# A change to a kernel

A Trainium2 kernel in raw Bass. Each change is traced through the code before it is run; then its result is given, and at the end why.

## The inputs

From the reference program:

~~~python
D_MODEL = 1024
BATCH = 1
SEQ = 256
DEPTH = 2
CHUNK = 64
N_META = 16
N_PAD = CHUNK - N_META
N_MIXERS = 2
RMS_EPS = 1e-6
L2_EPS = 1e-6
GDN_QK_HEADS = 8
GDN_V_HEADS = 16
GDN_HEAD_DIM = 128
GDN_CONV = 4
GDN_KEY_DIM = GDN_QK_HEADS * GDN_HEAD_DIM
GDN_VAL_DIM = GDN_V_HEADS * GDN_HEAD_DIM
GDN_QKV_DIM = 2 * GDN_KEY_DIM + GDN_VAL_DIM
GDN_IN = GDN_QKV_DIM + GDN_VAL_DIM + 2 * GDN_V_HEADS
ML_HEADS = 4
ML_QK_DIM = 128
ML_V_DIM = 256
ML_GATE_CAP = 15.0
ML_QK_TOT = ML_HEADS * ML_QK_DIM
ML_V_TOT = ML_HEADS * ML_V_DIM
ML_IN = 2 * ML_QK_TOT + 2 * ML_V_TOT + 2 * ML_HEADS
FFN_DIM = 2816
FFN_CONV = 3
N_GDN_LAYERS = (DEPTH + 1) // 2
N_ML_LAYERS = DEPTH // 2
CONV_WIDTH = 512
CONV_K = 3
SWA_HEADS = 8
SWA_KV_HEADS = 2
SWA_HEAD_DIM = 64
WINDOW = 128
SWA_BLOCK = 128
GLA_HEADS = 4
GLA_DK = 64
GLA_DV = 128
GLA_GATE_RANK = 16
GLA_GATE_TAU = 16.0
GLA_CHUNK = 64
MLA_HEADS = 4
MLA_Q_RANK = 256
MLA_KV_RANK = 128
MLA_NOPE = 64
MLA_ROPE = 32
MLA_V = 128
MLA_BLOCK = 128
def setup_inputs(seed=0):
    out = dict(first_inputs(seed))
    for name, value in second_inputs(seed + 1).items():
        if name != "x":
            out[name + "_2"] = value
    return out
def setup_inputs(seed=0):
    import zlib
    import numpy as np
    out = dict(_drawn_inputs(seed))
    spreads = {}
    factors = {'ev_sinks_2': 8.0,
     'od_gla_w_gate_2': 3.784,
     'od_gla_b_gate_2': 8.0,
     'od_gla_norm_g_2': 8.0,
     'od_mla_q_norm_g_2': 8.0,
     'od_mla_kv_norm_g_2': 8.0}
    for name, (base, spread) in spreads.items():
        noise = np.random.default_rng([zlib.crc32(name.encode()), seed]).standard_normal(out[name].shape)
        drawn = base * np.exp(spread * noise) if base else spread * noise
        out[name] = __import__('jax').numpy.asarray(drawn.astype(out[name].dtype))
    for name, factor in factors.items():
        out[name] = (out[name] * factor).astype(out[name].dtype)
    return out
~~~

## The kernel

This version passes the check below. Parts that the changes do not touch are left out, as marked.

~~~python
from contextlib import ExitStack
import numpy as np
import concourse.bass as bass
from concourse import mybir
from concourse.alu_op_type import AluOpType as ALU
F32 = mybir.dt.float32
F32R = mybir.dt.float32r
ACT = mybir.ActivationFunctionType
AX = mybir.AxisListType.X
P = 128
D = 1024
KC = D // P
N_META, SEQ = 16, 256
T1 = N_META + SEQ
# ... lines 15 to 18 left out
GK, GV, GD = 8, 16, 128
CHUNKS = ((0, T1 % P), (T1 % P, P), (T1 % P + P, P))
NCH, HEAD_T = len(CHUNKS), T1 % P
LEVELS = [1 << s for s in range(1, HEAD_T.bit_length() - 1)]
NF = NCH - 1
GROWS = 48
MH, MV = 4, 256
# ... lines 26 to 36 left out
WORK = 6720
# ... lines 38 to 46 left out
    def mark(self, name):
        self.seen += 1
        base, turns = self.loop or (0, 1)
        self.table[name] = (base, self.seen, turns)
        return self.sem, 1
    def repeat(self, turns):
        return _Repeat(self, turns)
    def at(self, name, i=None):
        if not self.counted and name not in self.table:
            return self.sem, 1
        base, seen, turns = self.table[name]
        per_turn = self.table.get(("per turn", base), 0)
        if i is None:
            return self.sem, base + (turns - 1) * per_turn + seen
        return self.sem, i * per_turn + (base + seen)
# ... lines 62 to 223 left out
def build(nc, stream, params, consts, mla, hs_in, out, table):
    ctx = ExitStack()
    def sb(name, shape):
        return ctx.enter_context(nc.sbuf_tensor(name, shape, F32))
    def sem(name):
        return ctx.enter_context(nc.semaphore(name))
    def shared(name, shape, other, other_shape):
        with nc.sbuf_tensor(name, shape, F32) as first:
            pass
        return first, ctx.enter_context(nc.sbuf_tensor(other, other_shape, F32R))
# ... lines 234 to 242 left out
    rs, rsr = shared("rs", [P, 2, T1], "rsr", [P, 2, T1])
    egr = ctx.enter_context(nc.sbuf_tensor("egr", [P, T1], F32R))
    pickr = ctx.enter_context(nc.sbuf_tensor("pickr", [P, 16], F32R))
# ... lines 246 to 248 left out
    tabs = sb("tabs", [P, NCH * GROWS + 6 * NCH * GV])
# ... lines 250 to 252 left out
    work = sb("work", [P, WORK])
    bank = [ctx.enter_context(nc.psum_tensor(f"bank{i}", [P, 512], F32)) for i in range(8)]
    def pv(name, k=0, n=1, rows=P):
        lo = AT[name][0] + k
        return par[0:rows, lo:lo + n]
    def cn(name, rows=P, lo=0, cols=None):
        a, b = CAT[name]
        return con[0:rows, a + lo:a + lo + cols if cols else b]
    ones, ident = cn("ones"), cn("ident")
    PLAIN = range(FIRST_BLOCK["gdn_in"] + 2 * GK + GV + AHEAD, FIRST_BLOCK["gdn_out"])
# ... lines 263 to 276 left out
    def S(phase, engine):
        key = f"{phase}_{engine}"
        if key not in steps:
            steps[key] = Steps(sem(key), table, key)
        return steps[key]
# ... lines 282 to 321 left out
    def split_all(engine, split, phase, lo=0, count=None):
# ... lines 323 to 338 left out
        mm = nc.tensor.matmul
# ... lines 340 to 398 left out
        def rows(k, i=None, ms=range(8), done=True):
# ... lines 400 to 428 left out
    def pe_sum(pe, name, g, src, T):
        pe.wait_ge(bank_free, g + 1)
        for m in range(KC):
            pe.wait_ge(*S("norm", "act").at(f"{name}_{m}"))
            last = nc.tensor.matmul(bank[g % 8][:, 0:T], ones, src(m), start=(m == 0), stop=(m == KC - 1))
        last.then_inc(*S("norm", "pe").mark(name))
    def act_scale(act, name, g, dst, T, count, eps, lo=0, meanwhile=lambda: None):
# ... lines 436 to 440 left out
    def first_pe(pe, name, g):
        own = head_v[:, 0:P]
        pe.wait_ge(*S("init", "pool").at("ones"))
# ... lines 444 to 453 left out
    def first_act(act, name, g):
# ... lines 455 to 457 left out
        act_scale(act, name, g, rs[:, 0, :], T1, D, eps_1)
# ... lines 459 to 461 left out
    def first_dve(dve, name, row):
# ... lines 463 to 468 left out
        for m in range(KC):
            nc.vector.scalar_tensor_tensor(y[:, m, :], hs[:, m, :], pv("norm_w", row * KC + m), rs[:, 0, :],
# ... lines 471 to 494 left out
    def keep_clock(pe, g, n, lo=0, t=0):
# ... lines 496 to 498 left out
    def sums_pe(pe, name, src, g, parts, T, lo=0):
        for m, first, last_one in parts:
# ... lines 501 to 504 left out
            last = nc.tensor.matmul(bank[g % 8][:, lo:T], ones, ap, start=first, stop=last_one)
# ... lines 506 to 508 left out
        lo = POST_FIRST[name]
# ... lines 510 to 515 left out
    def post_act(act, name, g, phase):
        lo = POST_FIRST[name]
# ... lines 518 to 522 left out
        nc.scalar.activation(rs[:, 1, lo:T1], bank[g % 8][:, lo:T1], ACT.Ln, bias=eps_1, scale=1.0 / D).then_inc(*S("norm", "act").mark(f"{name}_ln"))
        act.wait_ge(*S("norm", "act").at(f"{name}_ln"))
        nc.scalar.activation(rs[:, 1, lo:T1], rs[:, 1, lo:T1], ACT.Exp, scale=-0.5).then_inc(*S("norm", "act").mark(f"{name}_scale"))
    def post_dve(dve, name, g, row, split):
        v, lo = S("norm", "dve"), POST_FIRST[name]
# ... lines 528 to 541 left out
    def add_y(dve, name, m):
        v, t = S("norm", "dve"), slice(POST_FIRST[name], T1)
        g, row = banked[name]
        if m < IN_BANK:
            nc.vector.tensor_tensor(y[:, m, t], y[:, m, t], rs[:, 1, t], ALU.mult).then_inc(*v.mark(f"{name}_y{m}"))
        else:
            nc.vector.scalar_tensor_tensor(y[:, m, t], bank[(g - 8 + m) % 8][:, t], pv("norm_w", row * KC + m), rs[:, 1, t], ALU.mult, ALU.mult
# ... lines 549 to 553 left out
    def pair_sum(dve, name, m, T, lo=0):
# ... lines 555 to 557 left out
    def four_sum(dve, name, m, T, lo=0):
# ... lines 559 to 562 left out
    def fours_in_wave(pe, name, g, T, lo=0):
# ... lines 564 to 590 left out
    def next_act(act, post, name, row, g, phase):
# ... lines 592 to 598 left out
        act_scale(act, name, g, rs[:, 0, t], T1, D, eps_1, t.start, lambda: split_hi(act, fifth(phase)))
# ... lines 600 to 616 left out
    def conv_first(steps_, tag, tiles, taps, a, lo=0):
# ... lines 618 to 622 left out
    def conv_rest(dve, steps_, first, tag, tiles, i, taps, lo=0):
# ... lines 624 to 690 left out
    def ffn_dve(dve, f, g0):
        st, a_, b0 = S("ffn", "dve"), S("ffn", "act"), FIRST_BLOCK[f"up{f}"]
        T = T1 if f < 2 else T2
        dve.wait_ge(*S("norm", "act").at(f"pre{2 * f + 1}_scale" if f < 2 else f"ln{2 * f - 4}v_scale"))
        def pair(j, i, base):
            t, ii = base + 2 * j, 0 if i is None else i
            tiles = ffn_tiles(f, g0, j, i, base)
            def scaled(a):
                dve.wait_ge(block_used, ii * 8 + (b0 + t + a + 1))
                u = tiles[a][0][:, FFN_FIRST[f]:T]
                nc.vector.tensor_tensor(u, u, rs[:, 0, FFN_FIRST[f]:T], ALU.mult).then_inc(*st.mark(f"u{f}_{base}_{j}{a}"))
# ... lines 702 to 750 left out
    at = lambda ap, c: ap[:, CHUNKS[c][0]:CHUNKS[c][0] + CHUNKS[c][1]]
    wk = lambda lo, n: work[:, lo:lo + n]
    flat = lambda ap: ap.rearrange("p a b -> p (a b)")
    over = lambda ap, n: ap.unsqueeze(1).to_broadcast([ap.shape[0], n, ap.shape[1]])
    alone = lambda ap, n: ap.unsqueeze(2).to_broadcast([ap.shape[0], ap.shape[1], n])
    pairs_of = lambda ap, n: ap.rearrange("p (a t) -> p a t", t=n)
    FULL = slice(HEAD_T, T1)
    NB = GV * NF
    row_x, row_t = work[0:GROWS, 0:T1], work[0:GROWS, T1:2 * T1]
    eg_row, rk_row = work[0:GROWS, 4096:4096 + T1], work[0:GROWS, 4096 + T1:4096 + 2 * T1]
    ssq_row = work[0:GK, 6400:6400 + T1]
    o_row = work[0:GROWS, 6000:6000 + T1]
# ... lines 763 to 779 left out
    el0 = tabs[:, NCH * GROWS + 5 * NCH * GV:NCH * GROWS + 5 * NCH * GV + 2]
# ... lines 781 to 783 left out
    state = pairs_of(flat(xf[:, :, :])[:, 0:GV * P], P)
    qd_pair = lambda k: pairs_of(flat(xf[:, :, :])[:, 2048 + k % 4 * 512:2560 + k % 4 * 512], 256)
    d_buf, v_buf = ([flat(mix[:, :, :])[:, 768 * s + 256 * i:768 * s + 256 * i + 256] for i in range(3)] for s in range(2))
    vd_buf = [flat(mix[:, :, :])[:, 1536 + 256 * i:1792 + 256 * i] for i in range(2)]
    o_sq = [wk(4096 + T1 * i, T1) for i in range(7)]
    tok = tabs[:, 0:NCH * GROWS].rearrange("p (c r) -> p c r", r=GROWS)
    G_tok, bias, el, eG, gt = (tabs[:, NCH * GROWS + n * NCH * GV:NCH * GROWS + (n + 1) * NCH * GV] for n in range(5))
# ... lines 791 to 797 stand in the diff
    ORDER = [(k, c) for g in range(2) for c in (1, 2) for k in range(4 * g, 4 * g + 4)]
    NSTEP = len(ORDER)
    B_OUT = (2, 3, 4, 5, 6, 7, 0, 1)
    B_Y64 = ((2, 5), (7, 1))
    def gates_pe(pe, name, g, cols, base, width, T, rhs, ready):
        w = pv(base, 0, KC * width).rearrange("p (k n) -> p k n", k=KC)
        for n, (lo, m) in enumerate(cols):
# ... lines 805 to 810 left out
    def gdn_gates_act(act):
        g, a_ = G["gdn_g"], S("gdn", "act")
        A = nc.scalar.activation
        rows = lambda name: pv(name, rows=GROWS)
        act.wait_ge(*S("gates", "pe").at("gdn0"))
        A(row_x, bank[g % 8][0:GROWS, 0:T1], ACT.Identity, bias=rows("gdn_dt"), scale=rows("gdn_sign")).then_inc(bank_free, 1)
        act.wait_ge(bank_free, 8 + g + 1)
        A(row_t, row_x, ACT.Abs).then_inc(*a_.mark("abs"))
        A(rows("gdn_a_log"), rows("gdn_a_log"), ACT.Exp).then_inc(*a_.mark("ea"))
        act.wait_ge(*a_.at("abs"))
        A(row_t, row_t, ACT.Exp, scale=-1.0).then_inc(*a_.mark("e"))
        act.wait_ge(*a_.at("e"))
# ... lines 823 to 829 stand in the diff
        nc.vector.scalar_tensor_tensor(row_t, row_x, 0.0, row_t, ALU.max, ALU.add).then_inc(*v.mark("sp"))
        dve.wait_ge(*v.at("sp"))
        nc.vector.tensor_scalar(row_t, row_t, pv("gdn_a_log", rows=GROWS), -1.0, ALU.mult, ALU.mult).then_inc(*v.mark("rows"))
# ... lines 833 to 838 stand in the diff
            nc.gpsimd.tensor_tensor(dst, big[:, t, :], big[:, t, :], ALU.mult).then_inc(*pl.mark(f"sq{t}"))
    def gdn_in_tiles(j, i):
        lo = AT["gdn_conv"][0]
        W = par[:, lo:lo + 128].rearrange("p (t k) -> p t k", k=4)
# ... lines 843 to 864 left out
    Z0 = FIRST_BLOCK["gdn_in"] + 2 * GK + GV
    def z_pe(pe, j):
# ... lines 867 to 870 left out
        elif j == 1:
            pe.wait_ge(*S("gdn", "dve").at(f"kn{GK - 1}"))
        else:
            pe.wait_ge(*S("gdn", "act").at(f"z{j - 2}"))
# ... lines 875 to 884 left out
    def z_out_act(act, j):
        act.wait_ge(block_used, Z0 + j + 1)
        nc.scalar.activation(big[:, 32 + j, :], bank[3 + j % 2][:, 0:T1], ACT.Copy).then_inc(*S("gdn", "act").mark(f"z{j}"))
    def gdn_pe(pe):
        m, v, a_, pl = S("gdn", "pe"), S("gdn", "dve"), S("gdn", "act"), S("gdn", "pool")
        mm, tr = nc.tensor.matmul, nc.tensor.transpose
# ... lines 891 to 893 left out
        for c in range(NCH):
            last = tr(bank[6][:, c * GROWS:(c + 1) * GROWS], row_t[:, first(c)], ident[0:GROWS, 0:GROWS])
        last.then_inc(*m.mark("tok"))
        for k in range(GK):
            pe.wait_ge(*pl.at(f"sq{GK + k}"))
            last = mm(bank[7][0:GROWS, 0:T1], strip(k), sq[:, k, :], start=(k == 0), stop=(k == GK - 1))
        last.then_inc(*m.mark("ssk"))
# ... lines 901 to 912 stand in the diff
                last = mm(bank[0][0:GROWS, 0:T1], strip(k), mix[:, k, :], start=(k == 0), stop=(k == GK - 1))
            if k == GK - 1:
                last.then_inc(*m.mark("ssq"))
# ... lines 916 to 922 stand in the diff
            key_scale(k)
        query_squares(range(3, GK))
        for k in range(3, 6):
            key_scale(k)
        pe.wait_ge(*v.at("c_tmp"))
        pe.wait_ge(*a_.at("gt"))
        def transposed0(l):
            pe.wait_ge(*(v.at(f"U0_{l - 1}") if l else pl.at("cU")))
            for g in range(2):
                last = tr(bank[2][:, 256 + g * P:384 + g * P], U0[:, g * P:(g + 1) * P], ident)
# ... lines 933 to 943 left out
        def v_tokens(g):
            if g > 1:
                pe.wait_ge(*a_.at(f"vt{g - 2}"))
# ... lines 947 to 949 left out
            for a in range(2):
                for c in (1, 2):
                    last = tr(bank[KB[g % 2]][:, a * 256 + (c - 1) * P:a * 256 + c * P], at(big[:, 16 + 2 * g + a, :], c), ident)
            last.then_inc(*m.mark(f"vt{g}"))
        for k in range(GK):
# ... lines 955 to 965 left out
                pe.wait_ge(*a_.at(f"D{k - 2}"))
            if k == 0:
                pe.wait_ge(*a_.at("ssq"))
                pe.wait_ge(*v.at("g_row"))
# ... lines 970 to 976 stand in the diff
            for c in (1, 2):
                last = tr(bank[5][:, (c - 1) * P:c * P], at(kn, c), ident)
            last.then_inc(*m.mark(f"kt{k}"))
            if k == 0:
                key_scale(6)
                key_scale(7)
            if k == 1:
                pe.wait_ge(*pl.at("kn0"))
                mm(bank[2][:, 256:384], kn0, kn0, start=True, stop=True)
                mm(bank[2][:, 384:512], kn0, big[:, 0:8, 0:HEAD_T], start=True, stop=True).then_inc(*m.mark("ckk"))
            if k == 2:
                pe.wait_ge(*v.at("st"))
                pe.wait_ge(*a_.at("ckk"))
                mm(bank[2][:, 256:258], cn("later"), st[:, 0:2], start=True, stop=True).then_inc(*m.mark("cH"))
            if k == 3:
                pe.wait_ge(*pl.at("later1"))
                pe.wait_ge(*a_.at("el0"))
                for g in range(2):
                    last = mm(bank[2][:, 256 + g * P:384 + g * P], later_g[:, g * P:(g + 1) * P], cn("until"), start=True, stop=True)
                last.then_inc(*m.mark("cE"))
            if k == 4:
                z_pe(pe, 1)
                pe.wait_ge(*a_.at("cD"))
                tr(bank[2][:, 256:384], kn0, ident).then_inc(*m.mark("ckst"))
            if k == 5:
                pe.wait_ge(*a_.at("kst"))
                pe.wait_ge(*pl.at("v0"))
                for g in range(2):
                    last = tr(bank[2][:, 256 + g * P:384 + g * P], v0[:, g * P:(g + 1) * P], ident)
# ... lines 1006 to 1102 left out
        def prior(n):
# ... lines 1104 to 1111 left out
            mm(bank[n % 2][:, 0:256], at(big[:, 8 + k, :], c), flat(state[:, 2 * k:2 * k + 2, :]), start=True, stop=True).then_inc(*m.mark(f"P{n}"))
            if c == 1:
                if n:
                    pe.wait_ge(*v.at(f"qd{n - 1 if n != 8 else 3}"))
# ... lines 1116 to 1122 stand in the diff
            if n < 2:
                pe.wait_ge(*a_.at("u64_0"))
                pe.wait_ge(*v.at("u64_0"))
            if n == 1:
# ... lines 1127 to 1157 left out
        def squares(g, heads):
            for h in heads:
                pe.wait_ge(*a_.at(f"sq{h}"))
                last = mm(bank[7][0:GROWS, 0:T1], strip(h), o_sq[h % 7], start=False, stop=(h % 8 == 7))
                last.then_inc(*m.mark(f"ss{h}"))
        def first_square(g):
            if g:
# ... lines 1165 to 1171 stand in the diff
                prior(n)
            for h in ROWS_FIRST.get(n, ()):
                row(h)
            if 1 <= n <= NSTEP:
# ... lines 1176 to 1190 left out
    ROW_BANK = {5: 0, 6: 1, **{h: (7, 0, 1)[(h - 8) % 3] for h in range(8, 16)}}
    row_bank = lambda h: ROW_BANK.get(h, 6)
    def gdn_row_pe(pe, h):
        v, a_ = S("gdn", "dve"), S("gdn", "act")
        pe.wait_ge(*v.at(f"ro{h // 8}"))
# ... lines 1196 to 1202 stand in the diff
    def gdn_banks_read(pe, b):
        v, a_ = S("gdn", "dve"), S("gdn", "act")
        pe.wait_ge(*{2: a_.at("v14"), 3: a_.at("v15"), 4: v.at("o14"), 5: v.at("o15"), 6: v.at("f7"), 7: v.at("f14"),
                     0: v.at("f15"), 1: v.at("f13")}[b])
    def gdn_act(act):
        m, v, a_, pl = S("gdn", "pe"), S("gdn", "dve"), S("gdn", "act"), S("gdn", "pool")
        A = nc.scalar.activation
        act.wait_ge(*m.at("tok"))
        A(tabs[:, 0:NCH * GROWS], bank[6][:, 0:NCH * GROWS], ACT.Copy).then_inc(*a_.mark("tok"))
        act.wait_ge(*m.at("ssk"))
        A(rk_row, bank[7][0:GROWS, 0:T1], ACT.Ln, bias=con_eps[0:GROWS, 0:1]).then_inc(*a_.mark("rk_ln"))
        act.wait_ge(*a_.at("rk_ln"))
        A(rk_row, rk_row, ACT.Exp, scale=-0.5).then_inc(*a_.mark("rk"))
        act.wait_ge(*a_.at("rk"))
        A(rk_r, rk_row, ACT.Copy).then_inc(*a_.mark("rk_hi"))
        act.wait_ge(*m.at("sums"))
        A(g_row, bank[1][0:GROWS, 0:T1], ACT.Copy).then_inc(*a_.mark("g_hi"))
        A(eg_row, bank[1][0:GROWS, 0:T1], ACT.Exp).then_inc(*a_.mark("eg"))
# ... lines 1221 to 1224 left out
        A(ssq_row, bank[0][0:GK, 0:T1], ACT.Copy).then_inc(*a_.mark("ssq"))
        act.wait_ge(*a_.at("eg"))
        A(egr[0:GROWS, :], eg_row, ACT.Copy).then_inc(*a_.mark("eg_hi"))
# ... lines 1228 to 1232 left out
        def v_tokens(g):
            act.wait_ge(*m.at(f"vt{g}"))
            A(big[:, 16 + 2 * g:18 + 2 * g, FULL], pairs_of(bank[KB[g % 2]][:, :], 256), ACT.Copy).then_inc(*a_.mark(f"vt{g}"))
        for k in range(GK):
# ... lines 1237 to 1260 left out
            if k == 4:
                z_out_act(act, 1)
                act.wait_ge(*m.at("ckst"))
                for s in range(2):
                    A(kst[s], bank[2][:, 256:384], ACT.Copy, scale=cn("parity", P, s, 1)).then_inc(*a_.mark("kst" if s else "ksta"))
# ... lines 1266 to 1293 left out
        A(big[:, 16:32, 0:HEAD_T].rearrange("p (k g) i -> p g k i", g=2), bank[2][:, CB].rearrange("p (g k i) -> p g k i", g=2, k=GK),
# ... lines 1295 to 1327 left out
        def row_scale(g):
            ro = (g_row, rk_r)[g]
# ... lines 1330 to 1332 left out
            A(o_row, bank[7][0:GROWS, 0:T1], ACT.Ln, scale=1.0 / GD, bias=con_eps[0:GROWS, 1:2]).then_inc(*a_.mark(f"ln{g}"))
# ... lines 1334 to 1368 left out
    def gdn_hi(act, k):
        act.wait_ge(*S("gdn", "pe").at(f"P{NSTEP - 1}"))
        act.wait_ge(*S("gdn", "dve").at(f"f{k}"))
# ... lines 1372 to 1377 left out
    def gdn_dve(dve):
        m, v, a_, pl = S("gdn", "pe"), S("gdn", "dve"), S("gdn", "act"), S("gdn", "pool")
        tt, ts, stt = nc.vector.tensor_tensor, nc.vector.tensor_scalar, nc.vector.scalar_tensor_tensor
        dve.wait_ge(*a_.at("rk_hi"))
        tt(rk_r[32:48], rk_row[32:48], rk_r[32:48].bitcast(F32), ALU.subtract).then_inc(*v.mark("rk"))
        def key_scaled(k):
            dve.wait_ge(*m.at(f"rb{k}"))
            tt(big[:, 8 + k, :], big[:, 8 + k, :], bank[RB[k % len(RB)]][:, 0:T1], ALU.mult).then_inc(*v.mark(f"kn{k}"))
# ... lines 1386 to 1388 left out
        tt(g_row[32:48], bank[1][32:48, 0:T1], g_row[32:48].bitcast(F32), ALU.subtract).then_inc(*v.mark("g_row"))
# ... lines 1390 to 1392 left out
        by_c = lambda t: t.rearrange("p (c h) -> p c h", c=NCH)
        tt(by_c(bias), tok[:, :, GV:2 * GV], by_c(G_tok), ALU.subtract).then_inc(*v.mark("bias"))
        dve.wait_ge(*v.at("bias"))
        tt(el, bank[6][:, 192:240], bias, ALU.add).then_inc(*v.mark("ela"))
        tt(c_tmp.rearrange("p (t k g) -> p t k g", t=2, g=2), bank[6][:, 240:272].rearrange("p (t k g) -> p t k g", t=2, g=2),
           cn("khead").unsqueeze(1).unsqueeze(3).to_broadcast([P, 2, GK, 2]), ALU.mult).then_inc(*v.mark("c_tmp"))
        dve.wait_ge(*v.at("c_tmp"))
        nc.vector.reduce_sum(st.rearrange("p (t g) -> p t g", t=2), c_tmp.rearrange("p (t k g) -> p t g k", t=2, g=2), axis=AX).then_inc(*v.mark("st"))
        for k in range(3, GK):
            key_scaled(k)
        dve.wait_ge(*a_.at("eg_hi"))
        tt(egr[32:48, :], eg_row[32:48], egr[32:48, :].bitcast(F32), ALU.subtract).then_inc(*v.mark("eg"))
        dve.wait_ge(*a_.at("eG"))
        ts(eG, eG, -1.0, None, ALU.mult).then_inc(*v.mark("eG"))
        def below0(l):
            dve.wait_ge(*m.at(f"cX{l}"))
            tt(pairs_of(X0, P), pairs_of(bank[2][:, CB], P), over(cn("levels", P, l * P, P), 2), ALU.mult).then_inc(*v.mark(f"X0_{l}"))
# ... lines 1410 to 1412 left out
        for k in range(GK):
# ... lines 1414 to 1417 left out
        dve.wait_ge(*v.at(f"A{GK - 1}"))
# ... lines 1419 to 1473 left out
        for n in range(NSTEP + 3):
            if n < NSTEP:
# ... lines 1476 to 1483 left out
                if c == 1:
# ... lines 1485 to 1487 left out
                    tt(qd_pair(k), over(big[:, k, FULL], 2), pairs_of(bank[7][:, :], 256), ALU.mult).then_inc(*v.mark(f"qd{n}"))
            for h in ROWS_FIRST.get(n, ()):
                gdn_scaled(dve, h, row_bank(h))
            if 1 <= n <= NSTEP and ORDER[n - 1][1] == 1:
# ... lines 1492 to 1495 left out
                tt(pairs_of(vd_buf[(n - 1) % 2][:, :], P), pairs_of(v_buf[(n - 1) % 3][:, :], P),
                   alone(el[:, GV + 2 * k:GV + 2 * k + 2], P), ALU.mult).then_inc(*v.mark(f"vd{n - 1}"))
# ... lines 1498 to 1510 left out
            if n == 13:
                dve.wait_ge(*a_.at("ro0"))
                tt(g_row[32:48], o_row[32:48], g_row[32:48].bitcast(F32), ALU.subtract).then_inc(*v.mark("ro0"))
            for h in ROWS_LAST.get(n, ()):
                gdn_scaled(dve, h, row_bank(h))
# ... lines 1516 to 1518 left out
        tt(rk_r[32:48], o_row[32:48], rk_r[32:48].bitcast(F32), ALU.subtract).then_inc(*v.mark("ro1"))
        for h in range(8, 16):
            gdn_scaled(dve, h, row_bank(h))
    def gdn_scaled(dve, h, b):
        dve.wait_ge(*S("gdn", "pe").at(f"r{h}"))
        dve.wait_ge(*S("gdn", "pool").at(f"x{h}"))
        nc.vector.scalar_tensor_tensor(big[:, 32 + h, :], bank[b][:, 0:T1], pv("gdn_norm"), big[:, 32 + h, :], ALU.mult, ALU.mult
                                       ).then_inc(*S("gdn", "dve").mark(f"f{h}"))
# ... lines 1527 to 1534 left out
    def gdn_pool(pool):
        m, v, a_, pl = S("gdn", "pe"), S("gdn", "dve"), S("gdn", "act"), S("gdn", "pool")
        tt = nc.gpsimd.tensor_tensor
        pool.wait_ge(conv_taken, 8 + CONV0["gdn_in"] + 32)
        nc.gpsimd.memset(u_lane, 0.0).then_inc(*pl.mark("clear"))
        pool.wait_ge(*pl.at("clear"))
        nc.gpsimd.memset(wk(5120, 1024)[:, 0:1024:33], 1.0).then_inc(*pl.mark("eye"))
        nc.gpsimd.tensor_copy(v0.rearrange("p (g k i) -> p g k i", g=2, k=GK),
                              big[:, 16:32, 0:HEAD_T].rearrange("p (k g) i -> p g k i", g=2)).then_inc(*pl.mark("v0"))
        pool.wait_ge(*v.at(f"kn{GK - 1}"))
        nc.gpsimd.tensor_copy(kn0.rearrange("p (k i) -> p k i", k=GK), big[:, 8:16, 0:HEAD_T]).then_inc(*pl.mark("kn0"))
        pool.wait_ge(*v.at("st"))
        for g in range(2):
            tt(later_g[:, g * P:(g + 1) * P], cn("later"), st[:, g:g + 1].to_broadcast([P, P]), ALU.mult).then_inc(*pl.mark(f"later{g}"))
        for k in range(GK):
# ... lines 1550 to 1556 left out
            if k == 4:
                pool.wait_ge(*a_.at("cD"))
                pool.wait_ge(block_used, Z0 + 1)
                tt(pairs_of(D0, P), pairs_of(D0, P), over(cn("until"), 2), ALU.mult).then_inc(*pl.mark("cD"))
# ... lines 1561 to 1564 left out
                tt(pairs_of(U0, P), pairs_of(A0, P), over(cn("level0_t"), 2), ALU.mult).then_inc(*pl.mark("u0"))
                pool.wait_ge(*pl.at("u0"))
                tt(pairs_of(U0, P), over(ident, 2), pairs_of(U0, P), ALU.subtract).then_inc(*pl.mark("cU"))
        pool.wait_ge(*v.at(f"A{GK - 1}"))
        pool.wait_ge(*pl.at(f"att{GK - 1}"))
# ... lines 1570 to 1579 left out
    OFF = (0, T1, T1 + 144)
    r4 = lambda n: work[0:MH, n * T1:(n + 1) * T1]
    f_row, i_row, s_row, t4_row, bsum_row, cmax_row, m_row, c_row = (r4(n) for n in range(8))
    c_tok = work[:, 2180:2192]
    zbuf, pbuf = work[:, 2200:2632], [work[:, 2640:3072], work[:, 5992:6424]]
    em = [work[:, 3080:3352], work[:, 5720:5992]]
    rden = work[:, 3360:3632]
    vt = work[:, 3640:4408].rearrange("p (b d) -> p b d", b=3)
    n_sq = [work[:, 5176 + s * T1:5176 + (s + 1) * T1] for s in range(2)]
    d_sq = work[:, 6424:6424 + T1]
    ML_FIRST = 13
    _b = lambda n: bank[(G["ml_in"] + n) % 8]
    ML_A, ML_B, ML_C, ML_D, ML_E, ML_F = (_b(n) for n in (5, 6, 7, 10, 11, 12))
    ml_bank = lambda t: _b(t) if t < ML_FIRST else _b(8 + (t - ML_FIRST) % 2)
    VB = [(ML_D, ML_E)] + [(ML_A, ML_B)] * (MH - 1)
    def ml_gates_act(act, split):
        g, s, v = G["ml_in"], S("ml", "act"), S("ml", "dve")
        A = nc.scalar.activation
# ... lines 1598 to 1600 left out
        A(i_row, bank[g % 8][0:MH, 0:T1], ACT.Copy).then_inc(*s.mark("row_i"))
        A(f_row, bank[g % 8][32:32 + MH, 0:T1], ACT.Copy).then_inc(bank_free, 1)
        split(2)
        act.wait_ge(*v.at("row_f"))
        A(f_row, f_row, ACT.Identity, bias=pv("ml_fb", rows=MH)).then_inc(*s.mark("fb"))
        A(i_row, i_row, ACT.Identity, bias=pv("ml_ib", rows=MH)).then_inc(*s.mark("ib"))
        act.wait_ge(*s.at("fb"))
        A(f_row, f_row, ACT.Tanh, scale=1.0 / GATE_CAP).then_inc(*s.mark("tf"))
        act.wait_ge(*s.at("ib"))
        A(i_row, i_row, ACT.Tanh, scale=1.0 / GATE_CAP).then_inc(*s.mark("i"))
# ... lines 1611 to 1614 left out
        A(s_row, s_row, ACT.Exp, scale=-GATE_CAP).then_inc(*s.mark("ef"))
        act.wait_ge(*s.at("ef"))
        A(s_row, s_row, ACT.Ln, bias=1.0).then_inc(*s.mark("lf"))
# ... lines 1618 to 1629 left out
    def ml_product(dve, t):
        s = S("ml", "dve")
        dve.wait_ge(block_used, FIRST_BLOCK["ml_in"] + t + 1)
        nc.vector.tensor_tensor(big[:, ML_TILES[t - 1], :], ml_bank(t)[:, 0:T1], rs[:, 0, :], ALU.mult
                                ).then_inc(*((bank_free, 1) if t < ML_FIRST else s.mark(f"tile{t}")))
    def ml_tile_dve(dve, t):
        ml_product(dve, t)
        split_lo(dve, FIRST_BLOCK["ml_in"] + t + TAIL)
    def ml_gates_dve(dve):
# ... lines 1639 to 1644 stand in the diff
        tt(f_row, f_row, rs[0:MH, 0, :], ALU.mult).then_inc(*s.mark("row_f"))
        ml_product(dve, 1)
        ml_tile_dve(dve, 2)
        dve.wait_ge(*a_.at("lf"))
# ... lines 1649 to 1663 left out
        nc.vector.tensor_copy(cmax_row, mx).then_inc(*s.mark("cmax"))
        tt(m_row, mx, bsum_row, ALU.add).then_inc(*s.mark("m"))
        for t in range(9, 12):
            ml_tile_dve(dve, t)
    def ml_sigmoid(act, t):
        a_ = S("ml", "act")
        act.wait_ge(*((bank_free, 8 + G["ml_in"] + t + 1) if t < ML_FIRST else S("ml", "dve").at(f"tile{t}")))
# ... lines 1671 to 1683 left out
    def ml_tile_pe(pe, t):
# ... lines 1685 to 1688 left out
        else:
            pe.wait_ge(*S("ml", "dve").at(f"tile{t - 2}"))
# ... lines 1691 to 1693 left out
    def ml_tokens_pe(pe):
        m, v = S("ml", "pe"), S("ml", "dve")
        pe.wait_ge(*v.at("m"))
        pe.wait_ge(bank_free, 8 + G["ml_in"] + 8)
        for b, (lo, n) in enumerate(JB):
            last = nc.tensor.transpose(ML_C[0:n, 4 * b:4 * b + 4], c_row[:, lo:lo + n], ident[0:MH, 0:MH])
        last.then_inc(*m.mark("ctok"))
    def ml_weights_pe(pe, h):
# ... lines 1702 to 1710 stand in the diff
        last.then_inc(*m.mark(f"S{h}"))
    def ml_values_pe(pe, h):
        m, v, a_ = S("ml", "pe"), S("ml", "dve"), S("ml", "act")
        if h:
# ... lines 1715 to 1721 left out
        for d in range(2):
            for b, (lo, n) in enumerate(JB):
                last = nc.tensor.transpose(VB[h][d][0:n, b * P:(b + 1) * P], big[:, 8 + 2 * h + d, lo:lo + n], ident)
            last.then_inc(*m.mark(f"vt{h}{d}"))
    def ml_outputs_pe(pe, h):
        m, v, a_, pl = S("ml", "pe"), S("ml", "dve"), S("ml", "act"), S("ml", "pool")
        if h == 0:
            pe.wait_ge(bank_free, 8 + G["ml_in"] + 13)
        pe.wait_ge(*a_.at(f"vt{h}1"))
        if h:
            pe.wait_ge(*v.at(f"w{h - 1}1"))
# ... lines 1733 to 1740 stand in the diff
        pe.wait_ge(*a_.at(f"ds{h}"))
        for d in range(2):
            last = nc.tensor.matmul(ML_F[:, 0:T1], ones, n_sq[d], start=(d == 0), stop=(d == 1))
        last.then_inc(*m.mark(f"ss{h}"))
    def ml_pe(pe):
# ... lines 1746 to 1750 left out
        for h in range(MH):
            ml_outputs_pe(pe, h)
            if h + 1 < MH:
                ml_values_pe(pe, h + 1)
            ml_tile_pe(pe, 15 + 3 * h)
            if h + 1 < MH:
                ml_weights_pe(pe, h + 1)
            ml_norm_pe(pe, h)
            if h + 1 < MH:
                ml_tile_pe(pe, 16 + 3 * h)
                ml_tile_pe(pe, 17 + 3 * h)
    def ml_banks_read(pe, b):
        v = S("ml", "dve")
# ... lines 1764 to 1770 left out
    def ml_act(act):
        m, v, a_ = S("ml", "pe"), S("ml", "dve"), S("ml", "act")
        A = nc.scalar.activation
        step = lambda t: split_hi(act, FIRST_BLOCK["ml_in"] + t + TAIL)
        def weights(h):
# ... lines 1776 to 1778 left out
            A(em[h % 2], ML_B[:, 0:T1], ACT.Exp, scale=-2.0).then_inc(*a_.mark(f"em{h}"))
# ... lines 1780 to 1782 left out
        def values(h):
            for d in range(2):
                act.wait_ge(*m.at(f"vt{h}{d}"))
                bk = VB[h][d]
                A(vt[:, 0:2, d * P:(d + 1) * P], bk[:, 0:256].rearrange("p (b d) -> p b d", b=2), ACT.Copy).then_inc(*a_.mark(f"vta{h}{d}"))
                A(vt[0:16, 2, d * P:(d + 1) * P], bk[0:16, 256:384], ACT.Copy).then_inc(*a_.mark(f"vt{h}{d}"))
        def squares(h):
            for d in range(2):
# ... lines 1791 to 1793 left out
                A(n_sq[d], (ML_D, ML_E)[d][:, 0:T1], ACT.Square).then_inc(*a_.mark(f"sq{h}{d}"))
# ... lines 1795 to 1797 left out
            A(d_sq, ML_F[:, 0:T1], ACT.Square).then_inc(*a_.mark(f"ds{h}"))
        def scale(h):
# ... lines 1800 to 1802 left out
            A(rden, rden, ACT.Exp, scale=-0.5).then_inc(*a_.mark(f"rs{h}"))
# ... lines 1804 to 1811 left out
        for h in range(MH):
            squares(h)
            if h + 1 < MH:
# ... lines 1815 to 1817 left out
            if h + 1 < MH:
                weights(h + 1)
            scale(h)
            if h + 1 < MH:
# ... lines 1822 to 1830 left out
    def ml_dve(dve):
        m, v, a_ = S("ml", "pe"), S("ml", "dve"), S("ml", "act")
        ts, stt, tt = nc.vector.tensor_scalar, nc.vector.scalar_tensor_tensor, nc.vector.tensor_tensor
        def weights(h):
# ... lines 1835 to 1837 left out
            for b, (lo, n) in enumerate(JB):
                ts(zbuf[0:n, OFF[b]:OFF[b] + T1 - lo], ML_A[0:n, lo:T1], work[0:n, 2180 + 4 * b + h:2181 + 4 * b + h], 0.0,
                   ALU.subtract, ALU.max).then_inc(*v.mark(f"Z{h}" if b == 2 else f"Z{h}{b}"))
        def masked(h):
# ... lines 1842 to 1845 left out
            tt(pbuf[h % 2][:, 0:416], zbuf[:, 0:416], ML_C[:, 0:416], ALU.mult).then_inc(*v.mark(f"Pa{h}"))
            tt(pbuf[h % 2][0:16, 416:432], zbuf[0:16, 416:432], ML_C[0:16, 416:432], ALU.mult).then_inc(*v.mark(f"P{h}"))
# ... lines 1848 to 1851 left out
        def total(h):
# ... lines 1853 to 1856 left out
            stt(rden, d_sq, RMS_EPS * MV, ML_F[:, 0:T1], ALU.mult, ALU.add).then_inc(*v.mark(f"t{h}"))
        def scaled(h):
            dve.wait_ge(*a_.at(f"rs{h}"))
            for d in range(2):
                stt(mix[:, 2 * h + d, :], (ML_D, ML_E)[d][:, 0:T1], pv("ml_norm", 2 * h + d), rden, ALU.mult, ALU.mult).then_inc(*v.mark(f"w{h}{d}"))
# ... lines 1862 to 1882 left out
        for h in range(MH):
            larger(h)
            ml_tile_dve(dve, 15 + 3 * h)
            if h + 1 < MH:
                weights(h + 1)
            total(h)
            if h + 1 < MH:
                masked(h + 1)
            scaled(h)
            if h + 1 < MH:
# ... lines 1893 to 1898 left out
                    low(0)
                ml_tile_dve(dve, 17 + 3 * h)
        for h in (2, 3):
            gated(h)
# ... lines 1903 to 1908 stand in the diff
                o = pbuf[h % 2][0:n, OFF[b]:OFF[b] + n]
                nc.gpsimd.tensor_tensor(o, o, cn("upto")[0:n, 0:n], ALU.mult).then_inc(*pl.mark(f"P{h}" if b == 2 else f"P{h}{b}"))
    X = lambda k: hs[:, k, N_META:T1]
    yt, sqt = (lambda m: y[:, m, 0:T2]), (lambda m: sq[:, m, 0:T2])
    YSUM = 3
    def ln_src(name):
        def src(m):
            return ("dve", f"{name}_ysum{YSUM - 1}", rs[:, 1, 0:T2]) if m == 0 else ("dve", f"{name}_y{m}", yt(m))
# ... lines 1917 to 1922 left out
    def ln_act(act, n, which, layer, phase):
        name, g, a_ = f"ln{n}", G[f"lm{n}"], S("norm", "act")
# ... lines 1925 to 1936 left out
        act_scale(act, name + "v", g + 1, rs[:, 0, 0:T2], T2, D, eps_ln, meanwhile=lambda: split_hi(act, fifth(phase)) if phase else None)
    def ln_dve(dve, n, which, layer, phase, wide, split):
        name, g = f"ln{n}", G[f"lm{n}"]
        st, a_ = S("norm", "dve"), S("norm", "act")
        stt = nc.vector.scalar_tensor_tensor
        gain, beta = (pv(which, (2 * layer + s) * KC, KC) for s in range(2))
        total = rs[:, 1, 0:T2]
# ... lines 1944 to 1984 left out
    def residual_dve(dve, n, which, layer):
        st = S("norm", "dve")
        dve.wait_ge(*S("norm", "act").at(f"ln{n}v_scale"))
        for m in range(KC):
            nc.vector.scalar_tensor_tensor(yt(m), yt(m), pv(which, 2 * layer * KC + m), rs[:, 0, 0:T2], ALU.mult, ALU.mult
# ... lines 1990 to 2018 left out
        bk, wb, a_ = od_bank(t), w_bias[:, t % 8:t % 8 + 1], S("od", "act")
# ... lines 2020 to 2029 left out
    def od_product(dve, t):
        u = od_bank(t)[:, 0:T2]
        dve.wait_ge(block_used, FIRST_BLOCK["od_in"] + t + 1)
        nc.vector.tensor_tensor(u, u, rs[:, 0, 0:T2], ALU.mult).then_inc(*S("od", "dve").mark(f"u{t}"))
# ... lines 2034 to 2040 left out
    qrot = [work[0:96, 4160 + h * T2:4160 + (h + 1) * T2] for h in range(4)]
    krot = [work[0:96, 5184 + h * T2:5184 + (h + 1) * T2] for h in range(4)]
# ... lines 2043 to 2045 left out
    krr, tmp96 = work[0:96, 6208:6464], work[0:96, 6464:6720]
# ... lines 2047 to 2065 left out
    def swa_transposes(pe, j):
# ... lines 2067 to 2069 left out
        for t in range(8):
            kb, i = divmod(t, U)
            last = nc.tensor.transpose(bank[SCORE_BANKS[j][t // 4]][:, t % 4 * 128:t % 4 * 128 + 128],
                                       swa_p[j][:, i * W + kb * 128:i * W + kb * 128 + 128], ident)
# ... lines 2074 to 2100 left out
    def even_pe(pe):
        ev_tile_pe(pe, 6)
        pe.wait_ge(bank_free, 8 + G["ev_out"])
        for b in range(2):
            last = nc.tensor.transpose(bank[6][:, b * 128:(b + 1) * 128], big[:, 17, b * 128:(b + 1) * 128], ident)
        last.then_inc(*S("swa", "pe").mark("vt"))
# ... lines 2107 to 2124 left out
    def even_act(act):
        v, m, a_ = S("swa", "dve"), S("swa", "pe"), S("swa", "act")
        A = nc.scalar.activation
# ... lines 2128 to 2152 left out
        act.wait_ge(*m.at("vt"))
        A(vswa, bank[6][:, 0:256].rearrange("p (b d) -> p b d", b=2), ACT.Copy).then_inc(*a_.mark("vt"))
# ... lines 2155 to 2178 left out
    def even_dve(dve):
        v, m, a_, e = S("swa", "dve"), S("swa", "pe"), S("swa", "act"), S("ev", "dve")
        ts, stt, tt = nc.vector.tensor_scalar, nc.vector.scalar_tensor_tensor, nc.vector.tensor_tensor
        b0 = FIRST_BLOCK["ev_in"]
        mask, sinks = cn("swa_mask"), pv("sinks", 0, 8)
# ... lines 2184 to 2204 left out
        def masked(j):
# ... lines 2206 to 2209 left out
            mk = (mask if n else mask[:, 128:256]).unsqueeze(1).to_broadcast([P, per, W])
# ... lines 2211 to 2267 left out
    diag = [work[:, 128 * t:128 * t + 128] for t in range(2)]
    LA, LB = (work[:, 256 + 512 * s:768 + 512 * s].rearrange("p (b c) -> p b c", b=2) for s in range(2))
# ... lines 2270 to 2284 left out
        mm = nc.tensor.matmul
# ... lines 2286 to 2308 left out
        A, v, a_ = nc.scalar.activation, S("gla", "dve"), S("gla", "act")
# ... lines 2310 to 2319 left out
    def gla_keys_dve(dve, parts):
        v, tt = S("gla", "dve"), nc.vector.tensor_tensor
        b = decay_sum
        for part in parts:
            if part < PH:
                K4 = KG[part].rearrange("p t (n k) -> p t n k", k=64)
                r = RR[:, :, 0:NG].rearrange("p t (n g) -> p t n g", g=PH)[:, :, :, part]
                tt(K4, b.rearrange("p t (n k) -> p t n k", k=64), r.unsqueeze(3).to_broadcast([P, 2, NG // PH, 64]), ALU.subtract
# ... lines 2328 to 2330 left out
            else:
                n = part - PH
                size = 64 << n
                for t in range(2):
                    halves = b[:, t, :].rearrange("p (n two k) -> p n two k", two=2, k=size)
                    r = halves[:, :, 0, size - 1].unsqueeze(2).to_broadcast([P, T2 // (2 * size), size])
# ... lines 2337 to 2339 left out
    def gla_gate_pe(pe):
        mm = nc.tensor.matmul
# ... lines 2342 to 2344 left out
        for j in range(2):
            mm(OD_C[0][:, j * 256:(j + 1) * 256], glow[:, j * 128:(j + 1) * 128], pv("gla_w", 0, 256, 16), start=True, stop=False)
            for t in range(2):
                last = mm(OD_C[0][:, j * 256 + t * 128:j * 256 + t * 128 + 128], ones, diag[t], start=False, stop=(t == 1))
        last.then_inc(*S("gla", "pe").mark("gate"))
    def gla_cumulate_pe(pe):
        mm, upto = nc.tensor.matmul, cn("upto")
        pe.wait_ge(*S("gla", "dve").at("la"))
        for t in range(2):
            o, w = OD_C[0][:, t * 256:(t + 1) * 256], slice(t * 128, (t + 1) * 128)
            mm(o[:, 0:128], LA[:, 0, w], upto, start=True, stop=True)
            mm(o[:, 128:256], LA[:, 0, w], ones, start=True, stop=False)
            last = mm(o[:, 128:256], LA[:, 1, w], upto, start=False, stop=True)
        last.then_inc(*S("gla", "pe").mark("b"))
    def gla_values_pe(pe):
# ... lines 2360 to 2362 left out
        for h in range(4):
            for j in range(2):
                last = nc.tensor.transpose(OD_C[2 + j][:, h * 128:(h + 1) * 128], big[:, 4 + h, j * 128:(j + 1) * 128], ident)
        last.then_inc(*m.mark("vt"))
    def gla_outputs_pe(pe):
        mm, m, v, a_ = nc.tensor.matmul, S("gla", "pe"), S("gla", "dve"), S("gla", "act")
# ... lines 2369 to 2374 left out
        for h in range(4):
            pe.wait_ge(*a_.at(f"sq{h}"))
            mm(GB[h][:, 0:T2], ones, gs[h], start=True, stop=True).then_inc(*m.mark(f"ss{h}"))
# ... lines 2378 to 2406 left out
        if bank[b] in OD_X:
            pe.wait_ge(*S("od", "act").at(f"tile{15 + OD_X.index(bank[b])}"))
        elif bank[b] in OD_C[0:2]:
# ... lines 2410 to 2412 left out
    def odd_act(act):
        m, a_, d, dp = S("gla", "pe"), S("gla", "act"), S("mla", "act"), S("mla", "pe")
        A = nc.scalar.activation
# ... lines 2416 to 2435 left out
        for t in range(2):
            last = A(diag[t], ident, ACT.Copy, scale=pv("gla_b", t))
# ... lines 2438 to 2451 left out
        A(LB, LB, ACT.Exp, scale=-1.0).then_inc(*a_.mark("e"))
        act.wait_ge(*a_.at("e"))
        A(LB, LB, ACT.Ln, bias=1.0).then_inc(*a_.mark("ln"))
# ... lines 2455 to 2481 left out
        act.wait_ge(*m.at("vt"))
        for j in range(2):
            A(vg[:, j, :], OD_C[2 + j][:, :], ACT.Copy).then_inc(*a_.mark(f"vt{j}"))
# ... lines 2485 to 2510 left out
    def odd_dve(dve):
        m, v, a_, pl = S("gla", "pe"), S("gla", "dve"), S("gla", "act"), S("gla", "pool")
# ... lines 2513 to 2547 left out
        tt(groups(QG), groups(decay_sum), RR.unsqueeze(3).to_broadcast([P, 2, NG, GR]), ALU.subtract).then_inc(*v.mark("dq"))
# ... lines 2549 to 2584 left out
        a_, pl = S("gla", "act"), S("gla", "pool")
# ... lines 2586 to 2615 left out
    def mla_norm_pe(pe):
        mm, a_ = nc.tensor.matmul, S("mla", "act")
# ... lines 2618 to 2620 left out
        mm(OD_C[1][:, T2:2 * T2], ones, csq[2], start=True, stop=True).then_inc(*S("mla", "pe").mark("ss"))
    def mla_heads_pe(pe):
        m, v, a_, mm = S("mla", "pe"), S("mla", "dve"), S("mla", "act"), nc.tensor.matmul
# ... lines 2624 to 2638 left out
        m, v, mm = S("mla", "pe"), S("mla", "dve"), nc.tensor.matmul
# ... lines 2640 to 2669 left out
        m, a_ = S("mla", "pe"), S("mla", "act")
        A = nc.scalar.activation
# ... lines 2672 to 2678 left out
        v, a_ = S("mla", "dve"), S("mla", "act")
# ... lines 2680 to 2751 left out
    def _(pool):
        nc.gpsimd.memset(head_v[:, :], 1.0).then_inc(*S("init", "pool").mark("ones"))
# ... lines 2754 to 2826 left out
    def _(dve):
        nc.vector.memset(rs[:, 0, 0:1], 0.0).then_inc(bank_free, 8)
        nc.vector.memset(rs[:, 1, 0:1], 0.0).then_inc(conv_taken, 8)
# ... lines 2830 to 2918 left out
~~~

## The check

Each version is built for the chip and then run in the instruction-level simulator with its race detector on. The run must end, and the outputs must be finite and agree with the reference within bounds. A version can fail by a data race, a semaphore race, a deadlock, NaN or inf, wrong values, a read of memory that it has not written, or a refusal by the build. The simulator fills memory that was never written with NaN and refuses most reads of bytes that still belong to an earlier tile.

## Change 1, to the kernel above

~~~diff
--- before.py
+++ after.py
@@ -791,7 +791,9 @@
     col = lambda t, c, h: t[:, c * GV + h:c * GV + h + 1]
     g_row, rk_r = rsr[0:GROWS, 0, :], rsr[0:GROWS, 1, :]
     strip = lambda t: cn("strip", P, 15 - t, GROWS)
-    pick = lambda t: pickr[0:GROWS, t:t + 1].to_broadcast([GROWS, P])
+    pick = lambda t: pickr[:, t:t + 1].to_broadcast([P, P])
+    g_all, rk_all = rsr[:, 0, :], rsr[:, 1, :]
+    ssq_all = work[:, 6400:6400 + T1]
     RB = (7, 4, 2)
     KB, EB = (6, 7), (0, 1)
     CB = slice(256, 512)
@@ -823,7 +825,7 @@
         A(row_t, row_t, ACT.Ln, bias=1.0).then_inc(*a_.mark("softplus"))
         A(identr[:, :], ident, ACT.Copy).then_inc(*a_.mark("identr"))
         A(negr[:, :], cn("neg_chunk"), ACT.Copy).then_inc(*a_.mark("negr"))
-        A(pickr[0:GROWS, :], cn("pick", GROWS), ACT.Copy).then_inc(*a_.mark("pickr"))
+        A(pickr[:, :], cn("pick"), ACT.Copy).then_inc(*a_.mark("pickr"))
     def gdn_gates_dve(dve):
         v, a_ = S("gdn", "dve"), S("gdn", "act")
         dve.wait_ge(*a_.at("softplus"))
@@ -833,6 +835,9 @@
     def gdn_squares_pool(pool):
         pl, c0 = S("gdn", "pool"), CONV0["gdn_in"]
         pool.wait_ge(*S("gates", "pe").at("gdn0"))
+        nc.gpsimd.memset(rs[:, :, :], 0.0).then_inc(*pl.mark("clear_rows"))
+        nc.gpsimd.memset(egr[:, :].bitcast(F32), 0.0).then_inc(*pl.mark("clear_eg"))
+        nc.gpsimd.memset(ssq_all, 0.0).then_inc(*pl.mark("clear_ssq"))
         for t in range(2 * GK):
             pool.wait_ge(conv_taken, 8 + c0 + t + 1)
             dst = (mix, sq)[t // GK][:, t % GK, :]
@@ -901,12 +906,12 @@
         z_pe(pe, 0)
         pe.wait_ge(bank_free, 8 + G["gdn_out"])
         pe.wait_ge(*a_.at("tok"))
-        mm(bank[6][:, 240:272], cn("spread", HEAD_T), tok[0:HEAD_T, 0, 0:32], start=True, stop=True)
+        mm(bank[6][:, 240:272], cn("spread"), tok[:, 0, 0:32], start=True, stop=True)
         upto = cn("upto")
         for c, (lo, n) in enumerate(CHUNKS):
-            mm(bank[1][0:GROWS, lo:lo + n], tok[0:n, c, :], upto[0:n, 0:n], start=True, stop=True)
-            mm(bank[6][:, 144 + c * GV:160 + c * GV], upto[0:n, :], tok[0:n, c, 0:GV], start=True, stop=True)
-            last = mm(bank[6][:, 192 + c * GV:208 + c * GV], ones[0:n, :], tok[0:n, c, 0:GV], start=True, stop=True)
+            mm(bank[1][0:GROWS, lo:lo + n], tok[:, c, :], upto[:, 0:n], start=True, stop=True)
+            mm(bank[6][:, 144 + c * GV:160 + c * GV], upto, tok[:, c, 0:GV], start=True, stop=True)
+            last = mm(bank[6][:, 192 + c * GV:208 + c * GV], upto[:, n - 1:n].to_broadcast([P, P]), tok[:, c, 0:GV], start=True, stop=True)
         last.then_inc(*m.mark("sums"))
         def query_squares(ks):
             for k in ks:
@@ -916,7 +921,7 @@
         def key_scale(k):
             if k >= len(RB):
                 pe.wait_ge(*v.at(f"kn{k - len(RB)}"))
-            mm(bank[RB[k % len(RB)]][:, 0:T1], pick(k), rk_r, start=True, stop=True).then_inc(*m.mark(f"rb{k}"))
+            mm(bank[RB[k % len(RB)]][:, 0:T1], pick(k), rk_all, start=True, stop=True).then_inc(*m.mark(f"rb{k}"))
         query_squares(range(3))
         pe.wait_ge(*v.at("rk"))
         for k in range(3):
@@ -970,7 +975,7 @@
             e = bank[EB[k % 2]]
             mm(pairs_of(e[:, :], P), identr[:, :], over(negr[:, :], 4), start=True, stop=False)
             for a in range(2):
-                last = mm(e[:, 256 * a:256 * a + 256], pick(2 * k + a), g_row[:, FULL], start=False, stop=(a == 1))
+                last = mm(e[:, 256 * a:256 * a + 256], pick(2 * k + a), g_all[:, FULL], start=False, stop=(a == 1))
             last.then_inc(*m.mark(f"E{k}"))
             if k:
                 pe.wait_ge(*a_.at(f"kt{k - 1}"))
@@ -1116,7 +1121,7 @@
                 else:
                     pe.wait_ge(*a_.at("u64_1"))
                 for a in range(2):
-                    last = mm(bank[7][:, 256 * a:256 * a + 256], pick(2 * k + a), egr[0:GROWS, FULL], start=True, stop=True)
+                    last = mm(bank[7][:, 256 * a:256 * a + 256], pick(2 * k + a), egr[:, FULL], start=True, stop=True)
                 last.then_inc(*m.mark(f"eg{n}"))
         def values(n):
             k, c = ORDER[n]
@@ -1165,7 +1170,7 @@
                 pe.wait_ge(*a_.at("ln0"))
             else:
                 pe.wait_ge(*v.at("qd11"))
-            mm(bank[7][0:GROWS, 0:T1], cn("qsum", GK), ssq_row, start=True, stop=False)
+            mm(bank[7][0:GROWS, 0:T1], cn("qsum"), ssq_all, start=True, stop=False)
         row = lambda h: gdn_row_pe(pe, h)
         for n in range(NSTEP + 2):
             if n < NSTEP:
@@ -1196,7 +1201,7 @@
         read = {0: v.at("S11"), 5: v.at("d14"), 6: v.at("d15"), 8: a_.at("ln1")}
         same = [g for g in range(h) if row_bank(g) == row_bank(h)]
         pe.wait_ge(*(read[h] if h in read else v.at(f"f{same[-1]}")))
-        nc.tensor.matmul(bank[row_bank(h)][:, 0:T1], pick(h), (g_row, rk_r)[h // 8], start=True, stop=True).then_inc(*S("gdn", "pe").mark(f"r{h}"))
+        nc.tensor.matmul(bank[row_bank(h)][:, 0:T1], pick(h), (g_all, rk_all)[h // 8], start=True, stop=True).then_inc(*S("gdn", "pe").mark(f"r{h}"))
     def gdn_rows_between(pe, k):
         for h in ((8, 9, 10), (11, 12, 13), (14, 15))[k]:
             gdn_row_pe(pe, h)
@@ -1639,6 +1644,7 @@
         s, a_ = S("ml", "dve"), S("ml", "act")
         ts, stt, tt = nc.vector.tensor_scalar, nc.vector.scalar_tensor_tensor, nc.vector.tensor_tensor
         dve.wait_ge(*S("norm", "act").at("pre2_scale"))
+        dve.wait_ge(*S("ml", "pool").at("clear"))
         split_lo(dve, FIRST_BLOCK["ml_in"] + 1 + TAIL)
         dve.wait_ge(bank_free, 8 + G["ml_in"] + 1)
         tt(i_row, i_row, rs[0:MH, 0, :], ALU.mult).then_inc(*s.mark("row_i"))
@@ -1702,9 +1708,9 @@
         m, v, a_ = S("ml", "pe"), S("ml", "dve"), S("ml", "act")
         if h:
             pe.wait_ge(*a_.at(f"vt{h}1"))
-        sel = ident[0:MH, h:h + 1].to_broadcast([MH, P])
-        nc.tensor.matmul(ML_A[:, 0:T1], sel, cmax_row, start=True, stop=True)
-        nc.tensor.matmul(ML_B[:, 0:T1], sel, m_row, start=True, stop=True).then_inc(*m.mark(f"rows{h}"))
+        sel = ident[:, h:h + 1].to_broadcast([P, P])
+        nc.tensor.matmul(ML_A[:, 0:T1], sel, work[:, 5 * T1:6 * T1], start=True, stop=True)
+        nc.tensor.matmul(ML_B[:, 0:T1], sel, work[:, 6 * T1:7 * T1], start=True, stop=True).then_inc(*m.mark(f"rows{h}"))
         pe.wait_ge(*v.at(f"P{h - 1}" if h else "ctok"))
         for b, (lo, n) in enumerate(JB):
             last = nc.tensor.matmul(ML_C[0:n, OFF[b]:OFF[b] + T1 - lo], big[:, 4 + h, lo:lo + n], big[:, h, lo:T1], start=True, stop=True)
@@ -1733,8 +1739,8 @@
         pe.wait_ge(*pl.at(f"P{h}"))
         for d in range(3):
             for b, (lo, n) in enumerate(JB):
-                w = ones[0:n, :] if d == 2 else work[0:n, 3640 + b * 256 + d * P:3640 + b * 256 + (d + 1) * P]
-                last = nc.tensor.matmul((ML_D, ML_E, ML_F)[d][:, lo:T1], w, pbuf[h % 2][0:n, OFF[b]:OFF[b] + T1 - lo], start=(b == 0), stop=(b == 2))
+                w = ones if d == 2 else vt[:, b, d * P:(d + 1) * P]
+                last = nc.tensor.matmul((ML_D, ML_E, ML_F)[d][:, lo:T1], w, pbuf[h % 2][:, OFF[b]:OFF[b] + T1 - lo], start=(b == 0), stop=(b == 2))
             last.then_inc(*m.mark(f"n{h}{d}"))
     def ml_norm_pe(pe, h):
         m, a_ = S("ml", "pe"), S("ml", "act")
@@ -1903,6 +1909,10 @@
             low(h)
     def ml_pool(pool):
         v, pl = S("ml", "dve"), S("ml", "pool")
+        nc.gpsimd.memset(work[:, 5 * T1:7 * T1], 0.0).then_inc(*pl.mark("clear_rows"))
+        nc.gpsimd.memset(vt[:, 2, :], 0.0).then_inc(*pl.mark("clear_vt"))
+        for q in pbuf:
+            nc.gpsimd.memset(q[:, 416:432], 0.0).then_inc(*pl.mark("clear"))
         for h in range(MH):
             pool.wait_ge(*v.at(f"P{h}"))
             for b, (lo, n) in enumerate(JB):
~~~

### Trace

1. Hunks in order.
 - `pick` becomes 128 rows of `pickr`; new names `g_all`, `rk_all` (all rows of `rsr`) and `ssq_all` (`work` 6400 to 6672).
 - `pickr` is filled on 128 rows by ScalarE.
 - `gdn_squares_pool` gains three memsets: `rs`, `egr`, `ssq_all`.
 - The `tok` matmuls into banks 6 and 1 contract over 128 rows; the totals use `upto[:, n - 1:n]` instead of `ones[0:n, :]`.
 - Key scale, E, eg, the ssq seed and the row matmuls use the 128-row operands.
 - `ml_gates_dve` waits for the pool mark `clear`.
 - `ml_weights_pe` reads 128 rows of `work` 1360 to 1904.
 - `ml_outputs_pe` reads 128 rows of `vt` and `pbuf`.
 - `ml_pool` gains four memsets.

2. `pickr` is allocated `[P, 16]`, and `A(pickr[:, :], cn("pick"), ...)` now writes all of it. With 16 columns, `pick(15)` is the last legal one. Rows 48 to 127 of `cn("pick")` come from `con`, whose packing is left out. If finite they meet zero moving rows and contribute nothing.

3. Does the `rs` memset destroy the norm scale? The pool first waits for `S("gates", "pe").at("gdn0")`. The printed reader of `rs[:, 0, :]` here is `first_dve`, which writes `y[:, m, :]`; the gate matmuls contract over KC = 8 blocks of the normed input. Their wait lines are left out, but the old code later put `rk_r` and `g_row` in the same bytes. The input is already scaled, so no printed GDN product needs `rs` again.

4. Does the memset precede the row writes? `A(rk_r, rk_row, ACT.Copy)` follows `rk_ln`, which waits for `ssk`. PE marks `ssk` after waiting for `pl.at(f"sq{GK + k}")`, k = 0 to 7. Those marks come after the three clears on the same semaphore, so the awaited count includes the clears' increments. `g_row` follows `sums`, behind the PE's `ssk` waits; `egr` follows `eg`; `ssq_row` follows `ssq`. All four row writes are behind the clears.

5. Do rows 48 to 127 stay zero until the last reader? Printed writes are `rk_r`, `g_row`, `egr[0:GROWS, :]` and `[32:48]` slices, all within 48 rows. `post_act` rewrites `rs[:, 1, lo:T1]` on all rows, but the old `r{h}` matmul already read rows 0 to 47 of the same columns. The row read has merely widened on partitions.

6. `ssq_all` ends at 6672, below WORK = 6720. `o_row` is 6000 to 6272 and `o_sq[6]` ends at 6000. `ssq_row` had to survive on 8 rows until `first_square(1)`. Whether the convolutions use columns 6400 up when the clear is issued depends on `gdn_in_tiles`, lines 843 to 864, which are left out. No printed GDN buffer overlaps.

7. `tok` rows. T1 = 272, so `CHUNKS` = (0,16), (16,128), (144,128). The transpose writes `bank[6][:, c * GROWS:(c + 1) * GROWS]` on all 128 partitions and ScalarE copies the whole table. Thus rows 16 to 127 of chunk 0 are written and finite, though not part of the chunk; the output height implies that they hold later tokens.

8. Sums with those rows. `upto[j, i]` is 1 for j <= i, as `mm(o[:, 0:128], LA[:, 0, w], upto)` uses it for a cumulative sum. For chunk 0 into bank 1, columns 0 to 15 are zero on rows 16 and up: unchanged. For totals, column 15 is one on rows 0 to 15, so exactly 16 tokens are summed; column 127 is all ones. The `spread` matmul needs zero rows from 16 up in `cn("spread")`; its definition is left out.

9. `bank[6][:, 144:160]` does change on rows 16 and up: it was the 16-token total and is now the running sum up to row i. `G_tok`, `bias` and `el` of chunk 0 inherit this. `el` there becomes total16 + tok − G_i, which grows by up to 111 decays. Is it read? Printed uses of `el` take `GV + 2 * k`, chunk 1; the head chunk uses `kn0`, `v0`, `st`, `el0` in a packed layout. The ScalarE exponentials at 1228 to 1232 are left out; a large exponent in those unused rows could overflow. It does not reach a printed result.

10. PE operands: step-0 broadcasts of one column were already stationary operands. Full partitions start at 0. `rsr` is read under its F32R handle and `rs` shares its bytes. `egr` is cleared through an F32 bitcast, and zero is exact either way. GpSimd memsets touch SBUF only.

11. ML rows. `work[:, 5 * T1:6 * T1]` is columns 1360 to 1632, `cmax_row`; the next 272 are `m_row`, ending at 1904 where `c_row` begins. Rows 4 to 127 are cleared, and `ident[:, h:h + 1]` is zero there for h = 0 to 3. `c_tok` starts at 2180 and `zbuf` at 2200, so nothing printed re-dirties them.

12. ML outputs. `JB` blocks are 128, 128 and 16 rows, as `OFF` = 0, 272, 416 and the 16-row slices show. For b = 2, `pbuf[...][:, 416:432]` is cleared at 3056 to 3072 and 6408 to 6424; rows 0 to 15 are then written by `P{h}`. `vt[:, 2, :]` is cleared at 4152 to 4408 and its rows 0 to 15 are copied per head. `d_sq` begins at 6424, untouched. With d = 2, `ones` meets zero rows of `pbuf`. Heads 0 and 1 first use the two buffers, heads 2 and 3 reuse them, and all printed writes to the tail stop at row 16.

13. Semaphore for the clears. `clear` is marked twice in the loop over `pbuf`; `self.table[name]` keeps the later count, 4 within this phase's steps. DVE waits for it before its ML row work. ScalarE's `vt` copies follow PE transposes behind `v.at("m")`-type waits, hence behind the clear. The other mark named `clear` belongs to `S("gdn", "pool")`, a different table key.

14. What stops the ML memsets from running too early? `ml_pool` has no wait in front of them; the first is `v.at(f"P{h}")` afterwards. Columns 4152 to 4408 overlap `o_sq[0]` (4096 to 4368), used for h = 0, 7, 14 in GDN. Safety rests on the last pool waits before `ml_pool`, including any pool work in the feed-forward phase. The pool block (2754 to 2826), the end of `gdn_pool` and lines 702 to 750 are left out. Pool work late in that phase would put the clears after the old readers; without it this is a race. The printed lines prove neither.

15. Weighing. Zero rows, chunk sums, names, counts and forward ordering close. The riskiest new access is the unguarded memset of `vt[:, 2, :]` and its companions, followed by `ssq_all` during convolutions and the overflow in unused `el` rows. The forward side closes with `dve.wait_ge(*S("ml", "pool").at("clear"))`; the backward side depends on unprinted pool waits. No certain failure stands on the printed lines, so a pass is forecast narrowly, with a data race as the main alternative.

Verdict before the run: it passes the check (chance of passing: 52 in 100).

### Result

The version read memory that it had not written, or went out of bounds.

~~~text
RuntimeError: Attempt to read data for sbuf tensor rsr (id: 19) accessed memory that's potentially conflicting with
  - rs (line 231, 
~~~

## Why change 1 failed

Another version passed the same check. Against the failing version:

~~~diff
--- before.py
+++ after.py
@@ -835,8 +835,9 @@
     def gdn_squares_pool(pool):
         pl, c0 = S("gdn", "pool"), CONV0["gdn_in"]
         pool.wait_ge(*S("gates", "pe").at("gdn0"))
-        nc.gpsimd.memset(rs[:, :, :], 0.0).then_inc(*pl.mark("clear_rows"))
+        nc.gpsimd.memset(rsr[:, :, :].bitcast(F32), 0.0).then_inc(*pl.mark("clear_rows"))
         nc.gpsimd.memset(egr[:, :].bitcast(F32), 0.0).then_inc(*pl.mark("clear_eg"))
+        nc.gpsimd.memset(tabs[:, 0:GROWS], 0.0).then_inc(*pl.mark("clear_tok"))
         nc.gpsimd.memset(ssq_all, 0.0).then_inc(*pl.mark("clear_ssq"))
         for t in range(2 * GK):
             pool.wait_ge(conv_taken, 8 + c0 + t + 1)
@@ -911,7 +912,7 @@
         for c, (lo, n) in enumerate(CHUNKS):
             mm(bank[1][0:GROWS, lo:lo + n], tok[:, c, :], upto[:, 0:n], start=True, stop=True)
             mm(bank[6][:, 144 + c * GV:160 + c * GV], upto, tok[:, c, 0:GV], start=True, stop=True)
-            last = mm(bank[6][:, 192 + c * GV:208 + c * GV], upto[:, n - 1:n].to_broadcast([P, P]), tok[:, c, 0:GV], start=True, stop=True)
+            last = mm(bank[6][:, 192 + c * GV:208 + c * GV], ones, tok[:, c, 0:GV], start=True, stop=True)
         last.then_inc(*m.mark("sums"))
         def query_squares(ks):
             for k in ks:
@@ -1213,7 +1214,9 @@
         m, v, a_, pl = S("gdn", "pe"), S("gdn", "dve"), S("gdn", "act"), S("gdn", "pool")
         A = nc.scalar.activation
         act.wait_ge(*m.at("tok"))
-        A(tabs[:, 0:NCH * GROWS], bank[6][:, 0:NCH * GROWS], ACT.Copy).then_inc(*a_.mark("tok"))
+        act.wait_ge(*pl.at("clear_ssq"))
+        A(tabs[0:HEAD_T, 0:GROWS], bank[6][0:HEAD_T, 0:GROWS], ACT.Copy).then_inc(*a_.mark("tok0"))
+        A(tabs[:, GROWS:NCH * GROWS], bank[6][:, GROWS:NCH * GROWS], ACT.Copy).then_inc(*a_.mark("tok"))
         act.wait_ge(*m.at("ssk"))
         A(rk_row, bank[7][0:GROWS, 0:T1], ACT.Ln, bias=con_eps[0:GROWS, 0:1]).then_inc(*a_.mark("rk_ln"))
         act.wait_ge(*a_.at("rk_ln"))
~~~

The fault is one of ownership between two tensors at one address. `shared` opens `rs` in a `with` that ends in `pass`, then allocates `rsr`. The message confirms the overlap by naming `rs` as the conflict for a read of `rsr`.

The change clears with `nc.gpsimd.memset(rs[:, :, :], 0.0)`, so those zeros belong to `rs`. Afterwards only rows 0 to 47 are rewritten under `rsr`, through `rk_r` and `g_row`. The widened `rk_all` and `g_all` also read rows 48 to 127, 80 rows last written through `rs`. The message names no instruction. The first such read is likely `key_scale(0)`, which multiplies `pick(0)` by `rk_all`.

The passing kernel had the same pair of tensors, but it read only `[0:GROWS]`, which the ScalarE copies had already written under `rsr`.

In the repair, `memset(rsr[:, :, :].bitcast(F32), 0.0)` writes the same zeros under the name that is read. That satisfies the ownership check and changes no byte. The deciding rule comes from the check's text and the message: most reads of bytes that still belong to an earlier tile are refused. On a chip the bytes are zero either way, and the PE waits reach the rows only after the clears, so only the checker objects; not run on a chip.

The trace in hindsight. Step 10 closed the question wrongly: "`rs` shares its bytes" was taken as sufficient, although the check goes by the tensor that wrote them. Step 4 traced the order of the clear and the row writes but not the name. Step 5 said the read "has merely widened on partitions"; those added partitions are the fault. Step 15 then listed "names" among the points that close, and ranked the `ml_pool` memsets as the riskiest access, with a data race as the main alternative; the name of the `rs` clear was the point left open. The body of `shared`, the `rs` memset, the 48-row writes and the 128-row `rk_all` read are all printed. The neighbouring `egr[:, :].bitcast(F32)` clear shows the form that keeps the name.

Step 9's count was also wrong. Rows 16 to 127 are 112 rows, so the excess in `G_tok` reaches 112 decays, not 111. The passing version does not have that exposure: it clears the surplus `tok` rows with `clear_tok`. Step 14's unguarded `ml_pool` clears stand unchanged in the passing version. The race detector accepted them there, which settles nothing about a chip.

To carry over. When a clear or a widened operand touches memory that two tensors share at one address, check for every added row that its last write used the same tensor name as the read, because this simulator refuses most such reads even when the bytes are right.
